# A change to a kernel

A Trainium2 kernel in Tile for eight cores. Each change is traced through the code before it is run; then its result is given, and at the end why.

## The inputs

From the reference program:

~~~python
D_MODEL = 1024
BATCH = 1
SEQ = 1024
DEPTH = 2
GRID_W = 64
N_MIXERS = 2
NA_HEADS = 16
NA_HEAD_DIM = D_MODEL // NA_HEADS
NA_KH = 8
NA_KW = 16
DA_HEADS = 8
DA_HEAD_DIM = D_MODEL // (2 * DA_HEADS)
Q_BLOCK = 128
T5_BUCKETS = 32
T5_MAX_DIST = 128
D_FF = 2816
CONV_WIDTH = 3
PLE_DIM = 256
N_NORMS = 5
N_A_LAYERS = (DEPTH + 1) // 2
N_B_LAYERS = DEPTH // 2
EPS = 1e-6
kernel_name = "hybrid_natten_diffattn_convglu_encoder"
_drawn_inputs = setup_float32
def setup_float32(seed: int = 0) -> dict:
    key = jax.random.key(0)
    ks = jax.random.split(key, 20)
    f32 = jnp.float32
    D, F = D_MODEL, D_FF
    nrm = lambda k, s: jax.random.normal(k, s, f32)
    return {
        'x': nrm(ks[0], (BATCH, SEQ, D)),
        'p': nrm(ks[1], (DEPTH, BATCH, SEQ, PLE_DIM)),
        'norm_g': 1.0 + 0.05 * nrm(ks[2], (DEPTH, N_NORMS, D)),
        'na_w_qkv': nrm(ks[3], (N_A_LAYERS, D, 3 * D)) * D ** -0.5,
        'na_rpb': 0.1 * nrm(ks[4], (N_A_LAYERS, NA_HEADS, 2 * NA_KH - 1, 2 * NA_KW - 1)),
        'na_w_o': nrm(ks[5], (N_A_LAYERS, D, D)) * D ** -0.5,
        'da_w_qkv': nrm(ks[6], (N_B_LAYERS, D, 3 * D)) * D ** -0.5,
        'da_lambda': 0.1 * nrm(ks[7], (N_B_LAYERS, 4, DA_HEAD_DIM)),
        'da_subln_g': 1.0 + 0.05 * nrm(ks[8], (N_B_LAYERS, 2 * DA_HEAD_DIM)),
        'da_w_o': nrm(ks[9], (N_B_LAYERS, D, D)) * D ** -0.5,
        't5_table': 0.1 * nrm(ks[10], (T5_BUCKETS, DA_HEADS)),
        'ffn_w_in': nrm(ks[11], (DEPTH, D, 2 * F)) * D ** -0.5,
        'ffn_conv_w': nrm(ks[12], (DEPTH, CONV_WIDTH, F)) * CONV_WIDTH ** -0.5,
        'ffn_conv_b': 0.02 * nrm(ks[13], (DEPTH, F)),
        'ffn_w_out': nrm(ks[14], (DEPTH, F, D)) * F ** -0.5,
        'ple_w_gate': nrm(ks[15], (DEPTH, D, D)) * D ** -0.5,
        'ple_w_proj': nrm(ks[16], (DEPTH, PLE_DIM, D)) * PLE_DIM ** -0.5,
    }
def setup_float32(seed=0):
    import zlib
    import numpy as np
    out = dict(_drawn_inputs(seed))
    spreads = {}
    factors = {'t5_table': 3.679, 'ffn_conv_b': 3.834}
    for name, (base, spread) in spreads.items():
        noise = np.random.default_rng([zlib.crc32(name.encode()), seed]).standard_normal(out[name].shape)
        drawn = base * np.exp(spread * noise) if base else spread * noise
        out[name] = __import__('jax').numpy.asarray(drawn.astype(out[name].dtype))
    for name, factor in factors.items():
        out[name] = (out[name] * factor).astype(out[name].dtype)
    return out
def setup_inputs():
    return {k: jnp.asarray(v).astype(jnp.bfloat16) for k, v in setup_float32(0).items()}
~~~

## The kernel

This version passes the check below. Parts that the changes do not touch are left out, as marked.

~~~python
from contextlib import ExitStack
import numpy as np
from concourse import bass, mybir
from concourse.libnrt import PhysicalAddress, get_dma_mask_from_physical, logical_to_physical_core_id
BF = mybir.dt.bfloat16
F32 = mybir.dt.float32
A = mybir.AluOpType
AF = mybir.ActivationFunctionType
GROUP = [list(range(8))]
D = 1024
NCH = 11
EPS = 1e-6
LAMBDA_INIT = 0.8 - 0.6 * float(np.exp(-0.3))
NEG = -1.0e30
T5_RUNS = [(-1023, 15), (-90, 14), (-63, 13), (-45, 12), (-31, 11), (-22, 10), (-15, 9), (-11, 8), (-7, 7),
           (-6, 6), (-5, 5), (-4, 4), (-3, 3), (-2, 2), (-1, 1), (0, 0), (1, 17), (2, 18), (3, 19), (4, 20),
           (5, 21), (6, 22), (7, 23), (8, 24), (12, 25), (16, 26), (23, 27), (32, 28), (46, 29), (64, 30), (91, 31)]
def input_shard_spec():
    c8 = ("core_a", "core_b", "hbm")
    return {
        "x": (None, c8, None),
        "p": (None, None, c8, None),
        "na_rpb": (None, c8, None, None),
        "t5_table": (None, c8),
        "ffn_conv_w": (None, None, "hbm"),
        "ffn_conv_b": (None, "hbm"),
        "ffn_w_out": (None, "hbm", None),
    }
def _np_bf16(a):
    import ml_dtypes
    return np.asarray(a, dtype=np.float32).astype(ml_dtypes.bfloat16)
def _onehot():
    oh = np.zeros((32, 2048), np.float32)
    ends = [r for r, _ in T5_RUNS[1:]] + [1024]
    for (s, b), e in zip(T5_RUNS, ends):
        oh[b, s + 1023:e + 1023] = 1.0
    return oh
def _mask():
    qc = 63 - np.arange(64)
    cs = np.clip(qc - 8, 0, 48)
    kc = np.arange(64)
    ok = (kc[None] >= cs[:, None]) & (kc[None] < cs[:, None] + 16)
    m = np.where(ok, 0.0, NEG).astype(np.float32)
    return np.concatenate([m, m], 0)
def kernel(tc, ins, outs):
# ... lines 46 to 52 left out
    rpb_s = nc.dram_tensor("rpb_s", [1, 1118], BF)
    t5_s = nc.dram_tensor("t5_s", [1, 2304], BF)
    with ExitStack() as es:
        cp = es.enter_context(tc.sbuf_pool(name="const", bufs=1))
# ... lines 57 to 60 left out
        st = es.enter_context(tc.sbuf_pool(name="stat", bufs=3))
        wqkv0 = cp.tile([128, 8, 3, 128], BF, name="wqkv0")
        wqkv1 = cp.tile([128, 8, 3, 128], BF, name="wqkv1")
        ident = cp.tile([128, 128], BF, name="ident")
        flip = cp.tile([128, 128], BF, name="flip")
        mask = cp.tile([128, 64], BF, name="mask")
        prm = [cp.tile([128, 128], BF, name=f"prm{l}") for l in range(2)]
        neghalf = cp.tile([128, 8], F32, name="neghalf")
        def load_prm(l, eng):
            eng.dma_start(out=prm[l][88:128, :], in_=ins["norm_g"][l].rearrange("n (k p) -> (n k) p", p=128))
            eng.dma_start(out=prm[l][0:33, :], in_=ins["ffn_conv_w"][l].rearrange("t (j p) -> (t j) p", p=128))
            eng.dma_start(out=prm[l][33:44, :], in_=ins["ffn_conv_b"][l].rearrange("(j p) -> j p", p=128))
        def load_qkv(w, src, j):
            nc.sync.dma_start(out=w[:, :, j, :],
                              in_=src[0, :, bass.ds(pid * 128 + j * 1024, 128)].rearrange("(k p) c -> p k c", p=128))
        wz = cp.tile([128, 128], BF, name="wz")
# ... lines 77 to 81 left out
        xres = ap_.tile([128, 1024], BF, name="xres", tag="xres")
        nc.sync.dma_start(out=xres[:], in_=x_d[0])
        ng0 = cp.tile([8, 128], BF, name="ng0")
# ... lines 85 to 93 left out
        tg = [wk.tile([128, 468], BF, name=f"tg{h}", tag="wT") for h in range(2)]
        te = cp.tile([128, 2, 14, 64], BF, name="te", tag="te")
        ti = [cp.tile([128, 9, 64], BF, name=f"ti{h}") for h in range(2)]
# ... lines 97 to 100 left out
        load_qkv(wqkv0, ins["na_w_qkv"], 2)
        nc.sync.dma_start(out=flip[:], in_=flip_d[:, :])
        def make_table(h):
            a = tg[h][:, 0:64]
            win = bass.AP(tensor=a.tensor, offset=a.offset, ap=[list(a.ap[0]), [31, 14], [1, 64]])
            nc.gpsimd.tensor_tensor(out=te[:, h], in0=win,
                                    in1=mask[:].unsqueeze(1).to_broadcast([128, 14, 64]), op=A.add)
        def make_table2(h):
            nc.gpsimd.tensor_copy(ti[h][:], te[:, h, 2:11, :])
            nc.gpsimd.memset(ti[h][64:128, 8, :], NEG)
            nc.gpsimd.memset(ti[h][0:64, 0, :], NEG)
        gb = [[None, None], [None, None]]
        def load_gb(l, after=None):
            for i, n in enumerate((1, 3)):
                g = cp.tile([128, 1024], BF, name=f"gb{l}{i}", tag=f"gb{i}")
                if after is not None:
                    nc.gpsimd.tensor_copy(g[0:1, 0:1], after)
                nc.sync.dma_start(out=g[:], in_=ins["norm_g"][l, n:n + 1, :].to_broadcast([128, 1024]))
                gb[l][i] = g
        def load_big(src, after=None, every=False):
            ts = []
            for q in range(4):
                t = wp.tile([128, 2, 1024], BF, name="wff", tag="wff")
                hold(t, after if q == 0 or every else None)
                nc.sync.dma_start(out=t[:], in_=src[256 * q:256 * (q + 1), :].rearrange("(k p) c -> p k c", p=128))
                ts.append(t)
            return ts
        def load_win(l, cols, after=None):
            t = wp.tile([128, 8, 256], BF, name="wff", tag="wff")
            hold(t, after)
            at = 0
            for c0, n in cols:
                nc.sync.dma_start(out=t[:, :, at:at + n],
                                  in_=ins["ffn_w_in"][l, :, bass.ds(par * 1408 + c0, n)]
                                  .rearrange("(k p) c -> p k c", p=128))
                at += n
            return t
        def load_wout(l, g, after=None):
            n = 2 if g < 5 else 1
            t = wp.tile([128, 2, 1024], BF, name="wff", tag="wff")
            hold(t, after)
            nc.sync.dma_start(out=t[:, 0:n, :], in_=ins["ffn_w_out"][l, 256 * g:256 * g + 128 * n, :]
                              .rearrange("(k p) c -> p k c", p=128))
            return t
        ORDER = (("v", 0), ("v", 1), ("v", 2), ("g", 0), ("g", 1), ("g", 2), ("v", 3), ("g", 3), ("v", 4), ("g", 4),
                 ("x", 5))
        def load_tail1(l, wo_src, after=None):
            w = {"val": {}, "gate": {}}
            w["wo"] = load_big(wo_src, after)
            w["proj"] = wp.tile([128, 2, 1024], BF, name="wff", tag="wff")
            nc.sync.dma_start(out=w["proj"][:], in_=ins["ple_w_proj"][l].rearrange("(k p) c -> p k c", p=128))
            w["p"] = cp.tile([128, 256], BF, name=f"p{l}", tag="p")
            nc.sync.dma_start(out=w["p"][:], in_=ins["p"][l, 0])
            return w
        def load_in(l, w, lo, hi, after=None):
            for kind, g in ORDER[lo:hi]:
                if kind == "x":
                    t = load_win(l, [(1280, 128), (2816 + 1280, 128)], after)
                    w["gate"][10], w["val"][10] = t[:, :, 0:128], t[:, :, 128:256]
                    continue
                t = load_win(l, [((2816 if kind == "v" else 0) + 256 * g, 256)], after)
                for i in range(2):
                    w["val" if kind == "v" else "gate"][2 * g + i] = t[:, :, i * 128:(i + 1) * 128]
        def hold(t, after):
            if after is not None:
                nc.gpsimd.tensor_copy(t[0:1, 0, 0:1], after)
        def load_tail2(l, w, after):
            w["out"] = [load_wout(l, g, after) for g in range(6)]
            w["plegate"] = load_big(ins["ple_w_gate"][l], after, True)
        S32 = 1.0 / 32.0
        def sq_act(src, acc, scale=S32):
            n = src.shape[-1]
            jk = wk.tile([128, 1024], BF, name="jkA", tag="jkA", bufs=1)
            nc.scalar.activation(jk[:, 0:n], src, AF.Square, scale=scale, accum_out=acc)
        def sq_dve(src, acc, scale, init):
            n = src.shape[-1]
            jk = ap_.tile([128, 1024], BF, name="jkD", tag="pp")
            nc.vector.tensor_tensor_reduce(out=jk[:, 0:n], in0=src, in1=src, scale=scale, scalar=init,
                                           op0=A.mult, op1=A.add, accum_out=acc)
        def pow_sum(a, b):
            w = a.shape[-1]
            s = st.tile([128, w], F32, name="psum_", tag=f"psum{w}")
            nc.gpsimd.tensor_tensor(out=s[:], in0=a, in1=b, op=A.add)
            r = st.tile([128, w], F32, name="prs", tag=f"prs{w}")
            nc.gpsimd.tensor_tensor(out=r[:], in0=s[:], in1=neghalf[:, 0:w], op=A.pow)
            return r
        def pow_eps(a, eps):
            w = a.shape[-1]
            s = st.tile([128, w], F32, name="psum_", tag=f"psum{w}")
            nc.gpsimd.tensor_scalar(out=s[:], in0=a, scalar1=eps, scalar2=None, op0=A.add)
            r = st.tile([128, w], F32, name="prs", tag=f"prs{w}")
            nc.gpsimd.tensor_tensor(out=r[:], in0=s[:], in1=neghalf[:, 0:w], op=A.pow)
            return r
        prmT = []
        def make_prm(l, pt):
            nc.tensor.transpose(pt[:, 0:128], prm[l][:], ident[:])
            t = cp.tile([128, 128], F32, name=f"prmT{l}")
            nc.vector.tensor_copy(t[:], pt[:, 0:128])
            prmT.append(t)
        def gcols(l, n, k, m=1):
            return prmT[l][:, 88 + n * 8 + k:88 + n * 8 + k + m]
        def hilo(r, w):
            hi = st.tile([128, w], BF, name="hi", tag=f"hi{w}")
            nc.vector.tensor_copy(hi[:], r)
            lo = st.tile([128, w], BF, name="lo", tag=f"lo{w}")
            nc.vector.tensor_tensor(out=lo[:], in0=r, in1=hi[:], op=A.subtract)
            return hi, lo
        def spread(dst, hi, lo, w):
            for t in range(w):
                for n, x in enumerate((hi, lo)):
                    nc.tensor.matmul(dst[:, t, :], lhsT=x[:, t:t + 1].to_broadcast([128, 128]), rhs=ident[:],
                                     start=(n == 0), stop=(n == 1))
        def rev(ap):
            return ap.rearrange("p (c j) -> p c j", j=128)[:, :, ::-1]
        def zero_q(QT):
            nc.gpsimd.memset(QT[64:128, 0, :], 0.0)
            nc.gpsimd.memset(QT[0:64, 1, :], 0.0)
        def evac_q(dst, pq, rb, kept):
            if kept:
                nc.gpsimd.tensor_tensor(out=dst.rearrange("p (c j) -> p c j", j=128), in0=rev(pq), in1=rev(rb),
                                        op=A.mult)
                return
            nc.vector.scalar_tensor_tensor(out=dst.rearrange("p (c j) -> p c j", j=128), in0=rev(pq), scalar=0.125,
                                           in1=rev(rb), op0=A.mult, op1=A.mult)
        def a2a(cc, sem, osend, orecv):
            inc = cc.remote_dma_broadcast_einops(orecv[:], osend[:], remote_sem=sem, rearrange="R p S f -> S p R f")
            cc.wait_inc(sem, inc, acquire=[orecv[:]])
        def swap(cc, sem, dst, src):
            for arm in tc.SwitchCoreId([mybir.EngineType.Pool], n=128):
                phys = arm.pa.phys
                pa = PhysicalAddress.from_phys(phys ^ 1)
                cc.remote_dma(dst, src, remote_sem=sem, pid=pa.pnc, routing_id=pa.rid,
                              dma_engine_mask=get_dma_mask_from_physical(phys, phys ^ 1))
            cc.wait_inc(sem, 16, acquire=[dst])
        def gather(cc, sem, dst, src):
            inc = cc.remote_dma_broadcast_einops(dst, src, remote_sem=sem, repeat="R p f -> S p R f")
            cc.wait_inc(sem, inc, acquire=[dst])
# ... lines 238 to 250 left out
        def recv_bufs(l):
            b = {}
            b["o"] = ap_.tile([128, 8, 128], BF, name=f"orecv{l}", tag="orecv")
            b["h2"] = ap_.tile([128, 8, 130], BF, name=f"h2P{l}", tag="h2P")
            b["y"] = [ap_.tile([128, 512], BF, name=f"yr{l}{n}", tag=f"yr{n}") for n in range(2)]
            b["every"] = ap_.tile([128, 10, 16], BF, name=f"every{l}")
            nc.gpsimd.memset(b["every"][:], 0.0)
            return b, [b["o"][:], b["h2"][:], b["y"][0][:], b["y"][1][:], b["every"][:]]
        def warm(p, n):
            for _ in range(n):
                nc.tensor.matmul(p[:, 0:512], lhsT=wz[:], rhs=wz[:].unsqueeze(1).to_broadcast([128, 4, 128]),
                                 start=True, stop=True)
        oh = cp.tile([128, 512], BF, name="oh")
        lam = cp.tile([128, 4, 64], BF, name="lam")
        sg = cp.tile([128, 1], BF, name="sg")
        def load_late(after):
            load_in(0, W0, 10, 11, after)
            for j in range(3):
                nc.gpsimd.tensor_copy(wqkv1[0:1, 0, j, 0:1], after)
                load_qkv(wqkv1, ins["da_w_qkv"], j)
            load_prm(1, nc.sync)
            for q in range(4):
                nc.sync.dma_start(out=t5[32 * q:32 * q + 32, q:q + 1], in_=ins["t5_table"][:, :])
                nc.sync.dma_start(out=oh[32 * q:32 * q + 32, :], in_=onehot_d[:, 512 * q:512 * q + 512])
            nc.sync.dma_start(out=lam[:], in_=ins["da_lambda"].rearrange("o a d -> o (a d)").to_broadcast([128, 256]))
            nc.sync.dma_start(out=sg[:], in_=ins["da_subln_g"].rearrange("o d -> d o"))
        class Nat:
            def __init__(self, c, ps):
                self.c, self.ps = c, ps
                if c < 2:
                    self.r0, self.nr, self.joff = 0, 8, 6 - 2 * c
                elif c >= 6:
                    self.r0, self.nr, self.joff = 8, 8, 14 - 2 * c
                else:
                    self.r0, self.nr, self.joff = 2 * c - 4, 9, None
                self.nk, self.k0 = self.nr * 64, self.r0 * 64
                self.S, self.sb, self.nm, self.E, self.pt, self.PT = [[None, None] for _ in range(6)]
            def scores(self, h):
                c, nk, k0 = self.c, self.nk, self.k0
                self.S[h] = self.ps.tile([128, 576], F32, name="S", tag="S", bufs=2)
                for n0 in range(0, nk, 512):
                    n1 = min(nk, n0 + 512)
                    nc.tensor.matmul(self.S[h][:, n0:n1], lhsT=QT[:, h, c * 128:(c + 1) * 128],
                                     rhs=KT[:, k0 + n0:k0 + n1], start=True, stop=True)
            def mx(self, h):
                nk = self.nk
                bias = ti[h][:] if self.joff is None else te[:, h, self.joff:self.joff + 8, :]
                self.sb[h] = wk.tile([128, 576], F32, name="sb", tag="sb1")
                self.nm[h] = st.tile([128, 1], F32, name="nm", tag="nm")
                nc.vector.tensor_tensor_reduce(out=self.sb[h][:, 0:nk], in0=self.S[h][:, 0:nk],
                                               in1=bias.rearrange("p r c -> p (r c)"), scale=-1.0, scalar=3.0e38,
                                               op0=A.add, op1=A.min, accum_out=self.nm[h][:])
            def exp(self, h):
                nk = self.nk
                E = wk.tile([128, 640], BF, name="E", tag="h", bufs=4)
                if nk % 128:
                    nc.gpsimd.memset(E[:, 576:640], 0.0)
                nc.scalar.activation(E[:, 0:nk], self.sb[h][:, 0:nk], AF.Exp, bias=self.nm[h][:], scale=-1.0)
                self.E[h] = E
            def turn(self, h):
                nk, E = self.nk, self.E[h]
                self.pt[h] = pt = self.ps.tile([128, 640], BF, name="pt", tag="pt", bufs=2)
                for j in range((nk + 64) // 128):
                    nc.tensor.transpose(pt[:, j * 128:(j + 1) * 128], E[:, j * 128:(j + 1) * 128], ident[:])
            def copy(self, h, cpy):
                nk, pt = self.nk, self.pt[h]
                self.PT[h] = PT = wk.tile([128, 5, 128], BF, name="PT", tag="PT")
                n = (nk + 64) // 128
                cpy(PT[:, 0:n, :], pt[:, 0:n * 128])
            def values(self, between=lambda: None):
                nk, k0 = self.nk, self.k0
                self.po = po = self.ps.tile([128, 512], F32, name="po", tag="po", bufs=2)
                for h in range(2):
                    if h:
                        between()
                    PT = self.PT[h]
                    n = (nk + 64) // 128
                    for j in range(n):
                        nc.tensor.matmul(po[:, h * 65:(h + 1) * 65], lhsT=PT[:, j, :],
                                         rhs=V[:, k0 // 128 + j, h * 65:(h + 1) * 65], start=(j == 0),
                                         stop=(j == n - 1))
            def recip(self):
                self.pv = po = self.po[:, 0:130].rearrange("p (h d) -> p h d", h=2)
                self.rr = rr = st.tile([128, 2], F32, name="rr", tag="rr")
                nc.vector.reciprocal(out=rr[:].unsqueeze(2), in_=po[:, :, 64:65])
            def norm(self):
                po, rr = self.pv, self.rr
                self.o = wk.tile([128, 128], BF, name="o", tag="o")
                nc.vector.tensor_tensor(out=self.o[:].rearrange("p (h d) -> p h d", h=2),
                                        in0=po[:, :, 0:64],
                                        in1=rr[:].unsqueeze(2).to_broadcast([128, 2, 64]), op=A.mult)
            def flip(self):
                nc.tensor.matmul(self.po[:, 256:384], lhsT=self.o[:], rhs=flip[:], start=True, stop=True)
            def send(self):
                nc.scalar.copy(osend[:, self.c, :], self.po[:, 256:384])
        def project_kq(pk, pq, alloc, w, xg, rg, KT, QT, order, keep, qs=range(4)):
            rb = ap_.tile([128, 1024], F32, name="rb", tag="xB") if 3 in qs else None
            P = {1: pk, 0: pq}
            def mm(q, kk, j, half):
                k = 2 * q + kk
                nc.tensor.matmul(P[j][half][:], lhsT=w[:, k, j, :],
                                 rhs=xg[:, q, 4 * half:4 * half + 4, kk * 128:(kk + 1) * 128],
                                 start=(k == 0), stop=(k == 7))
            for q in qs:
                if q == 3:
                    hi, lo = hilo(rg, 8)
                    je = st.tile([128, 1], F32, name="je", tag="sqr", bufs=1)
                    nc.scalar.activation(je[:], lo[:, 0:1], AF.Exp)
                    for half in range(2):
                        rbp = alloc("rbp")
                        spread(rbp[:].rearrange("p (t q) -> p t q", t=4), hi[:, 4 * half:4 * half + 4],
                               lo[:, 4 * half:4 * half + 4], 4)
                        nc.scalar.copy(rb[:, half * 512:(half + 1) * 512], rbp[:])
                    for j, half in order:
                        for kk in range(2):
                            mm(q, kk, j, half)
                else:
                    for kk in range(2):
                        for j, half in order:
# ... lines 370 to 372 left out
            src = {x: P[x[0]][x[1]][:] for x in order}
            def scale(x):
                j, half = x
                s = slice(half * 512, (half + 1) * 512)
                eng = nc.gpsimd if x in keep else nc.vector
                if j == 1:
                    eng.tensor_tensor(out=KT[:, s], in0=src[x], in1=rb[:, s], op=A.mult)
                    return
                for h in range(2):
                    p = slice(h * 64, (h + 1) * 64)
                    evac_q(QT[p, h, s], src[x][p], rb[p, s], x in keep)
            for x in keep:
                t = wk.tile([128, 512], F32, name="raw", tag="t2")
                nc.scalar.activation(t[:], src[x], AF.Copy, scale=1.0 if x[0] else 0.125)
                src[x] = t[:]
            for x in order:
                if x not in keep:
                    scale(x)
            return scale
        def project_v(pv, ts, w, xg):
            for t in ts:
                for k in range(8):
                    nc.tensor.matmul(pv[t // 4][:, t % 4, :], lhsT=xg[:, k // 2, t, k % 2 * 128:k % 2 * 128 + 128],
                                     rhs=w[:, k, 2, :], start=(k == 0), stop=(k == 7))
        def scale_v(pv, V, rg, heads):
            n = 128 // heads
            out = V[:, :, 0:128] if heads == 1 else V[:]
            out = out.rearrange("p t (h d) -> p t h d", h=heads)[:, :, :, 0:n]
            src = [p[:].rearrange("p t (h d) -> p t h d", h=heads) for p in pv]
            for h in range(heads):
                nc.vector.tensor_tensor(out=out[:, 0:4, h], in0=src[0][:, :, h],
                                        in1=rg[:, 0:4].unsqueeze(2).to_broadcast([128, 4, n]), op=A.mult)
            for t in range(4, 8):
                nc.scalar.activation(out[:, t], src[1][:, t - 4], AF.Copy, scale=rg[:, t:t + 1])
        ALL = {mybir.EngineType.PE, mybir.EngineType.Activation, mybir.EngineType.DVE, mybir.EngineType.Pool}
        QT = ap_.tile([128, 2, 1024], BF, name="QT", tag="xC")
        KT = ap_.tile([128, 1024], BF, name="KT", tag="KT")
        V = ap_.tile([128, 8, 130], BF, name="V", tag="V")
        osend = ap_.tile([128, 8, 128], BF, name="osend0", tag="osend")
        h0T = ap_.tile([128, 8, 128], BF, name="h0T", tag="h1T")
        xg0 = b16.tile([128, 4, 8, 256], BF, name="xg0", tag="b16")
        rg0_ = ap_.tile([128, 8, 1], F32, name="rg0")
# ... lines 415 to 420 left out
        with tc.psum_pool(name="psA", bufs=2, reuse_waits="tile") as ps:
            def ft(name="f"):
                return ps.tile([128, 512], F32, name=name, tag="f", bufs=6)
            def trt(name="tr"):
                return ps.tile([128, 1024], BF, name=name, tag="tr", bufs=2)
# ... lines 426 to 428 left out
            je0 = st.tile([128, 1], F32, name="je0", tag="st1", bufs=1)
# ... lines 430 to 432 left out
            g0T = st.tile([128, 8], F32, name="g0T", tag="g0T", bufs=1)
# ... lines 434 to 440 left out
            ss0 = st.tile([128, 1], F32, name="ss0", tag="sqr", bufs=1)
            sq_act(xres[:], ss0[:])
            for q in range(4):
                k = 2 * q
                src = pts[q // 2][:, q % 2 * 256:q % 2 * 256 + 256]
                if q % 2 == 0:
                    nc.vector.tensor_tensor(out=h0T[:, k:k + 2, :], in0=src.rearrange("p (k t) -> p k t", k=2),
                                            in1=g0T[:, k:k + 2].unsqueeze(2).to_broadcast([128, 2, 128]), op=A.mult)
                else:
                    for i in range(2):
                        nc.scalar.activation(h0T[:, k + i, :], src[:, i * 128:(i + 1) * 128], AF.Copy,
                                             scale=g0T[:, k + i:k + i + 1])
                if q == 2:
                    rown0 = pow_eps(ss0[:], EPS)
                    gather(cc0, cc0.sems[9], rg0_[:], rown0[:])
                gather(cc0, cc0.sems[5 + q], xg0[:, q], h0T[:, k:k + 2, :].rearrange("p k t -> p (k t)"))
            make_prm(0, ps.tile([128, 1024], BF, name="prp", tag="f", bufs=6))
# ... lines 458 to 466 left out
            t5 = cp.tile([128, 4], BF, name="t5")
# ... lines 468 to 471 left out
        with tc.psum_pool(name="psB", bufs=2, reuse_waits="tile") as ps:
            N_ = [Nat(c, ps) for c in range(8)]
            pv = [ps.tile([128, 4, 128], F32, name="pv", tag="po", bufs=2) for _ in range(2)]
# ... lines 475 to 492 left out
            N_[1].mx(1)
            N_[0].copy(0, nc.vector.tensor_copy)
            N_[1].exp(1)
            N_[0].copy(1, nc.scalar.copy)
            scale_v(pv, V, rg0, 2)
            for h in range(2):
                N_[2].scores(h)
            N_[0].values()
            for c in range(2, 10):
                d = N_[c] if c < 8 else None
                b = N_[c - 1] if c < 9 else None
                a = N_[c - 2] if c > 1 else None
                if c == 2:
                    b.turn(0)
# ... lines 507 to 511 left out
                if b:
                    b.copy(0, nc.vector.tensor_copy)
                    if c == 8:
                        idle = ps.tile([128, 576], F32, name="S", tag="S", bufs=2)
                        warm(idle, 2)
                    b.turn(1)
                    if c < 8:
                        b.copy(1, nc.scalar.copy)
                if a:
                    a.norm()
                if c == 8:
                    b.copy(1, nc.vector.tensor_copy)
                if c < 7:
                    N_[c + 1].scores(0)
# ... lines 526 to 529 left out
                if a:
                    a.flip()
                if d:
                    d.turn(0)
                if b:
                    b.values(lambda: warm(idle, 2) if c == 8 else None)
                if c < 7:
                    N_[c + 1].scores(1)
                if d:
                    d.exp(1)
                if a:
                    a.send()
        TT = cp.tile([128, 1920], BF, name="TT", tag="te")
        lamn = cp.tile([128, 1], F32, name="lamn")
        subg = cp.tile([128, 1], F32, name="subg")
        def layer1_prep(pt, y):
            make_prm(1, pt)
            brow = cp.tile([128, 4, 4], BF, name="brow")
            for n in range(4):
                nc.tensor.matmul(y[:, n * 4:n * 4 + 4], lhsT=oh[:, n::4], rhs=t5[:], start=True, stop=True)
            nc.vector.tensor_copy(brow[:].rearrange("p q n -> p n q"),
                                  y[:, 0:16].rearrange("p (n q) -> p n q", n=4))
            nc.sync.dma_start(out=t5_s[0, 0:2048].rearrange("(q p n) -> p q n", q=4, n=4), in_=brow[:])
            nc.sync.dma_start(out=TT[:], in_=bass.AP(tensor=t5_s, offset=0, ap=[[1, 128], [1, 1920]]))
            sl_ = st.tile([128, 2], F32, name="sl", tag="sl", bufs=1)
            lj = wk.tile([128, 64], F32, name="lj", tag="lj", bufs=1)
            for i in range(2):
                nc.vector.tensor_tensor_reduce(out=lj[:], in0=lam[:, 2 * i, :], in1=lam[:, 2 * i + 1, :], scale=1.0,
                                               scalar=0.0, op0=A.mult, op1=A.add, accum_out=sl_[:, i:i + 1])
            el = st.tile([128, 2], F32, name="el", tag="s4", bufs=1)
            nc.scalar.activation(el[:], sl_[:], AF.Exp)
            nc.vector.tensor_tensor(out=lamn[:], in0=el[:, 1:2], in1=el[:, 0:1], op=A.subtract)
            nc.vector.tensor_scalar(out=lamn[:], in0=lamn[:], scalar1=-LAMBDA_INIT, scalar2=None, op0=A.add)
            nc.vector.tensor_scalar(out=subg[:], in0=sg[:], scalar1=1.0 - LAMBDA_INIT, scalar2=None, op0=A.mult)
        PARTS = (slice(0, 512), slice(512, 768), slice(768, 1024))
        class Tail:
            def __init__(self, l, W, osend, res, cc, sems, B, ps):
                self.l, self.W, self.osend, self.res0 = l, W, osend, res
                self.cc, self.sems, self.B, self.ps = cc, sems, B, ps
            def a(self, name="a"):
                return self.ps.tile([128, 512], F32, name=name, tag="a", bufs=3)
            def b(self, name="b"):
                return self.ps.tile([128, 512], F32, name=name, tag="b", bufs=3)
            def tr(self, name="tr"):
                return self.ps.tile([128, 1024], BF, name=name, tag="tr", bufs=2)
            def p_turn(self):
                W = self.W
                self.pT = wk.tile([128, 2, 128], BF, name="pT", tag="pT", bufs=1)
                pt = self.tr()
                for k in range(2):
                    nc.tensor.transpose(pt[:, k * 128:(k + 1) * 128], W["p"][:, k * 128:(k + 1) * 128], ident[:])
                nc.vector.tensor_copy(self.pT[:], pt[:, 0:256])
            def p_mult(self):
                self.py = [self.b() for _ in range(2)]
                for n in range(2):
                    for k in range(2):
                        nc.tensor.matmul(self.py[n][:], lhsT=self.pT[:, k, :],
                                         rhs=self.W["proj"][:, k, n * 512:(n + 1) * 512],
                                         start=(k == 0), stop=(k == 1))
            def p_out(self):
                self.pp = ap_.tile([128, 1024], BF, name="pp", tag="pp")
                for n in range(2):
                    nc.scalar.activation(self.pp[:, n * 512:(n + 1) * 512], self.py[n][:], AF.Copy, scale=0.5)
            def begin(self, res, ssr):
                self.tmp = wk.tile([128, 1024], BF, name="tmp", tag="sb1")
                self.sy, self.s1, self.s2 = [st.tile([128, 3], F32, name=f"sn{i}", tag=f"sn{i}", bufs=1) for i in range(3)]
                self.res, self.ssr = res, ssr
            def part(self, i, y, g):
# ... lines 598 to 600 left out
                if i:
                    self.squares(i - 1)
                nc.vector.tensor_tensor(out=self.tmp[:, s], in0=y[:, 0:n], in1=g[:, s], op=A.mult)
                jk = wk.tile([128, 512], BF, name="jkP", tag="sb1")
                nc.vector.tensor_tensor_reduce(out=jk[:, 0:n], in0=self.res[:, s], in1=self.tmp[:, s], scale=2.0 / D,
                                               scalar=0.0, op0=A.mult, op1=A.add, accum_out=self.s1[:, i:i + 1])
                add = nc.gpsimd.tensor_tensor
                if i == 0:
                    hs = st.tile([128, 4], F32, name="hs", tag="hs", bufs=1)
                    self.h1, self.h2, self.hy, self.he = [hs[:, i:i + 1] for i in range(4)]
                elif i == 1:
                    add(out=self.hy, in0=self.sy[:, 0:1], in1=self.sy[:, 1:2], op=A.add)
                    nc.gpsimd.tensor_scalar(out=self.he, in0=self.hy, scalar1=EPS, scalar2=None, op0=A.add)
                else:
                    self.r = pow_sum(self.he, self.sy[:, 2:3])
                    add(out=self.h1, in0=self.s1[:, 0:1], in1=self.s1[:, 1:2], op=A.add)
                    add(out=self.h2, in0=self.s2[:, 0:1], in1=self.s2[:, 1:2], op=A.add)
                    self.squares(2)
            def squares(self, i):
                sq_act(self.tmp[:, PARTS[i]], self.s2[:, i:i + 1])
            def total(self):
                r = self.r
                tt = st.tile([128, 4], F32, name="tt", tag="tt", bufs=2)
                a, b, c, d = [tt[:, i:i + 1] for i in range(4)]
                add = nc.vector.tensor_tensor
                add(out=a, in0=self.h2, in1=self.s2[:, 2:3], op=A.add)
                add(out=b, in0=self.h1, in1=self.s1[:, 2:3], op=A.add)
                nc.vector.scalar_tensor_tensor(out=c, in0=a, scalar=r[:], in1=b, op0=A.mult, op1=A.add)
                nc.vector.scalar_tensor_tensor(out=d, in0=c, scalar=r[:], in1=self.ssr, op0=A.mult, op1=A.add)
                return d
            def add(self, outt, res, s):
                nc.vector.scalar_tensor_tensor(out=outt[:, s], in0=self.tmp[:, s], scalar=self.r[:], in1=res[:, s],
                                               op0=A.mult, op1=A.add)
            def project(self):
                l, W, B = self.l, self.W, self.B
# ... lines 636 to 639 left out
                hO = ap_.tile([128, 8, 130], BF, name=f"h2O{l}", tag="h2O")
                nc.gpsimd.memset(hO[:, :, 0:1], 0.0)
                nc.gpsimd.memset(hO[:, :, 129:130], 0.0)
                x1 = ap_.tile([128, 1024], F32, name=f"x1{l}", tag=("xA", "xB")[l])
                self.x1, self.hO = x1, hO
                res = self.res0
                ssr = st.tile([128, 1], F32, name="ssr", tag="ssr", bufs=1)
                sqr = st.tile([128, 1], F32, name="sqr", tag="sqr", bufs=1)
# ... lines 648 to 651 left out
                if l == 1:
                    resb = wk.tile([128, 1024], BF, name="resb", tag="h", bufs=4)
# ... lines 654 to 664 left out
                r2 = st.tile([128, 1], F32, name="r2", tag="r2", bufs=1)
                nc.gpsimd.tensor_tensor(out=r2[:], in0=self.ss1, in1=neghalf[:, 0:1], op=A.pow)
                self.add(x1, res, PARTS[0])
                d0 = wk.tile([128, 128], BF, name="d0", tag="d", bufs=4)
                nc.vector.tensor_scalar(out=d0[:], in0=ident[:], scalar1=r2[:], scalar2=None, op0=A.mult)
                d1 = wk.tile([128, 128], BF, name="d1", tag="d", bufs=4)
                nc.vector.tensor_scalar(out=d1[:], in0=ident[:], scalar1=r2[:], scalar2=self.r[:], op0=A.mult,
                                        op1=A.mult)
                pts = [self.ps.tile([128, 512], F32, name="hT_", tag="tr", bufs=2) for _ in range(2)]
                pts = [pts[0], pts[1], self.a("hT_"), self.a("hT_")]
# ... lines 675 to 684 left out
            def evac2(self, pt, l, norm, k, dst):
                if k % 4 == 0:
                    for i in range(2):
                        nc.scalar.activation(dst(k + i, 1), pt[:, i * 128:(i + 1) * 128].unsqueeze(1), AF.Copy,
                                             scale=gcols(l, norm, k + i))
                else:
                    nc.vector.tensor_tensor(out=dst(k, 2), in0=pt[:, 0:256].rearrange("p (k t) -> p k t", k=2),
                                            in1=gcols(l, norm, k, 2).unsqueeze(2).to_broadcast([128, 2, 128]),
                                            op=A.mult)
            def share(self):
                l, hO, hP, every = self.l, self.hO, self.B["h2"], self.B["every"]
                edges = ap_.tile([128, 16], BF, name=f"edges{l}")
# ... lines 697 to 709 left out
            def ffn(self):
# ... lines 711 to 713 left out
                def do_val(g, sides):
                    if g not in vals:
                        vals[g] = self.a("pv")
                    v = vals[g][:].rearrange("p (i s t) -> p i s t", i=2, s=2)
                    for i in range(2 if g < 5 else 1):
                        for s in sides:
                            for k in range(8):
                                nc.tensor.matmul(v[:, i, s, :], lhsT=W["val"][2 * g + i][:, k, :],
                                                 rhs=(hO, hP)[s][:, k, 1:129], start=(k == 0), stop=(k == 7))
                gv = ap_.tile([128, NCH, 2, 128], BF, name="gv", tag="gv")
                P = prmT[l]
# ... lines 725 to 735 left out
                jg = st.tile([128, 1], F32, name="jg", tag="sqr", bufs=1)
                nc.scalar.activation(jg[:], self.ssr[:], AF.Gelu_apprx_tanh)
                def finish(g, t2):
                    n = 2 if g < 5 else 1
                    ge = wk.tile([128, 2, 2, 128], BF, name="ge", tag="ge")
                    nc.scalar.activation(ge[:, 0:n], t2[:, 0:n], AF.Gelu_apprx_tanh)
                    v = vals[g][:].rearrange("p (i s t) -> p i s t", i=2, s=2)
                    nc.vector.tensor_tensor(out=gv[:, 2 * g:2 * g + n], in0=v[:, 0:n], in1=ge[:, 0:n], op=A.mult)
                for g in range(6):
                    n = 2 if g < 5 else 1
                    t2 = wk.tile([128, 2, 2, 128], F32, name="t2", tag="t2")
                    for i in range(n):
                        j = 2 * g + i
                        pg = self.b("pg") if j % 5 < 3 else self.ps.tile([128, 512], F32, name="pg", tag="tr", bufs=2)
# ... lines 750 to 754 left out
                        t0 = wk.tile([128, 2, 128], F32, name="t0", tag="t0")
                        nc.scalar.activation(t0[:], pg[:, :, 1:129], AF.Identity, scale=P[:, 11 + j:12 + j],
                                             bias=P[:, 33 + j:34 + j])
                        t1 = wk.tile([128, 2, 128], F32, name="t1", tag="t1")
                        nc.vector.scalar_tensor_tensor(out=t1[:], in0=pg[:, :, 0:128], scalar=P[:, j:j + 1],
                                                       in1=t0[:], op0=A.mult, op1=A.add)
                        nc.vector.scalar_tensor_tensor(out=t2[:, i], in0=pg[:, :, 2:130],
                                                       scalar=P[:, 22 + j:23 + j], in1=t1[:], op0=A.mult, op1=A.add)
                    finish(g, t2)
                    if 1 < g < 5:
                        do_val(g + 1, (0, 1))
                def wout(py, side, s, js, stop):
                    for j in js:
                        nc.tensor.matmul(py[:, 0:s.stop - s.start], lhsT=gv[:, j, side, :],
                                         rhs=W["out"][j // 2][:, j % 2, s],
                                         start=(j == 0), stop=(stop and j == NCH - 1))
                xh = ap_.tile([128, 1024], F32, name=f"xh{l}", tag="xC")
                nc.vector.tensor_tensor(out=xh[:], in0=x1[:], in1=self.pp[:], op=A.add)
                ys = [ap_.tile([128, 512], BF, name=f"ys{l}{n}", tag=f"ys{n}") for n in range(2)]
# ... lines 774 to 777 left out
                for n in range(2):
                    nc.scalar.copy(ys[n][:], yP[n][:])
                    swap(self.cc, self.sems[3 + n], B["y"][n][:], ys[n][:])
                g = gb[l][1]
                x1b = wk.tile([128, 1024], BF, name="x1b", tag="h", bufs=4)
                nc.vector.tensor_copy(x1b[:], x1[:])
                h4T = ap_.tile([128, 8, 128], BF, name=f"h4T{l}", tag="hkT")
                x2p = ap_.tile([128, 1024], F32, name=f"x2{l}", tag=("xB", "xA")[l])
# ... lines 786 to 793 left out
                pts = [self.ps.tile([128, 512], F32, name="xT", tag="tr", bufs=2) for _ in range(2)]
# ... lines 795 to 799 left out
                dr = wk.tile([128, 128], BF, name="dr", tag="o")
                nc.vector.tensor_scalar(out=dr[:], in0=ident[:], scalar1=self.r[:], scalar2=None, op0=A.mult)
                ss2 = self.total()
                for k in range(8):
# ... lines 804 to 807 left out
                s4 = st.tile([128, 1], F32, name="s4", tag="s4", bufs=1)
                nc.gpsimd.tensor_scalar(out=s4[:], in0=ss2, scalar1=4.0, scalar2=None, op0=A.mult)
                r4 = st.tile([128, 1], F32, name="r4", tag="r4", bufs=1)
                nc.gpsimd.tensor_tensor(out=r4[:], in0=s4[:], in1=neghalf[:, 0:1], op=A.pow)
# ... lines 812 to 814 left out
            def ple(self, q, h4T, r4, x2p, dst):
# ... lines 816 to 820 left out
                th = wk.tile([128, 256], BF, name="th", tag="t0")
                nc.scalar.activation(th[:], y[:, 0:256], AF.Tanh, scale=r4[:])
                u = wk.tile([128, 256], BF, name="u", tag="t1")
                nc.vector.tensor_tensor(out=u[:], in0=th[:], in1=self.pp[:, s], op=A.mult)
                nc.vector.tensor_tensor(out=dst, in0=u[:], in1=x2p[:, s], op=A.add)
                if q < 2:
                    self.add(x2p, self.xh, PARTS[q + 1])
                return u
        osend1 = ap_.tile([128, 8, 128], BF, name="osend1", tag="osend")
        KT1 = ap_.tile([128, 1024], BF, name="KT1", tag="KT")
        V1 = ap_.tile([128, 8, 130], BF, name="V1", tag="V")
        h1T = ap_.tile([128, 8, 128], BF, name="h1T", tag="h1T")
        W1 = {}
        with tc.psum_pool(name="psT0", bufs=1, reuse_waits="tile") as ps:
            T = Tail(0, W0, osend, xres, cc0, cc0.sems, B0, ps)
# ... lines 836 to 839 left out
            xg = b16.tile([128, 4, 8, 256], BF, name="xg", tag="b16")
            fin = b16.tile([128, 4, 8, 256], BF, name="fin", tag="b16")
            rg3 = ap_.tile([128, 8, 1], F32, name="rg")
# ... lines 843 to 846 left out
            xb3 = wk.tile([128, 1024], BF, name="xb3", tag="h", bufs=4)
            x3 = ap_.tile([128, 1024], F32, name="x30", tag="xA")
            ss4 = st.tile([128, 4], F32, name="ssq", tag="ss4")
            us = []
            def turn_out(q):
                s = slice(q * 256, (q + 1) * 256)
                pt = T.tr()
                for i in range(2):
                    k = 2 * q + i
                    nc.tensor.transpose(pt[:, i * 128:(i + 1) * 128], xb3[:, k * 128:(k + 1) * 128], ident[:])
                for i in range(2):
                    k = 2 * q + i
                    nc.scalar.activation(h1T[:, k, :], pt[:, i * 128:(i + 1) * 128], AF.Copy, scale=gcols(1, 0, k))
                gather(cc, cc.sems[q], xg[:, q], h1T[:, 2 * q:2 * q + 2, :].rearrange("p k t -> p (k t)"))
                sq_act(xb3[:, s], ss4[:, q:q + 1])
                nc.vector.tensor_tensor(out=x3[:, s], in0=us[q][:], in1=x2p[:, s], op=A.add)
            for q in range(5):
                if q < 4:
                    us.append(T.ple(q, h4T, r4, x2p, xb3[:, q * 256:(q + 1) * 256]))
                if q == 2:
                    QT1 = ap_.tile([128, 2, 1024], BF, name="QT1", tag="xC")
                if q == 4:
                    pq = [T.a("pq"), T.ps.tile([128, 512], F32, name="pq1", tag="tr", bufs=2)]
# ... lines 870 to 875 left out
            st1 = st.tile([128, 1], F32, name="st1", tag="st1", bufs=1)
# ... lines 877 to 882 left out
        with tc.psum_pool(name="psI", bufs=1, reuse_waits="tile") as ps:
            class Dif:
                def __init__(self, i):
                    self.i = i
                    self.S, self.sb, self.nm = [None, None], [None, None], [None, None]
                    self.E, self.dg, self.sm = [None, None], [None, None], [None, None]
                def scores(self, m):
                    i = self.i
                    self.S[m] = ps.tile([128, 1024], F32, name="S", tag="S", bufs=2)
                    for n in range(2):
                        nc.tensor.matmul(self.S[m][:, n * 512:(n + 1) * 512],
                                         lhsT=QT1[:, m, i * 128:(i + 1) * 128],
                                         rhs=KT1[:, n * 512:(n + 1) * 512], start=True, stop=True)
                def mx(self, m):
                    i = self.i
                    self.sb[m] = wk.tile([128, 1024], F32, name="sb1", tag="sb1")
                    self.nm[m] = st.tile([128, 1], F32, name="nm", tag="nm")
                    nc.vector.tensor_tensor_reduce(out=self.sb[m][:], in0=self.S[m][:],
                                                   in1=TT[:, 896 - 128 * i:1920 - 128 * i], scale=-1.0, scalar=3.0e38,
                                                   op0=A.add, op1=A.min, accum_out=self.nm[m][:])
                def exp(self, m):
                    e = wk.tile([128, 1024], BF, name="e", tag="h", bufs=4)
                    sm = st.tile([128, 1], F32, name="sm", tag="sm")
                    nc.scalar.activation(e[:], self.sb[m][:], AF.Exp, bias=self.nm[m][:], scale=-1.0, accum_out=sm[:])
                    self.E[m], self.sm[m] = e, sm
                def diag(self, m):
                    r = st.tile([128, 1], F32, name="r", tag="r")
                    nc.vector.reciprocal(out=r[:], in_=self.sm[m][:])
                    d = wk.tile([128, 128], BF, name="d", tag="d", bufs=4)
                    eng = nc.vector if self.i == 7 and m == 1 else nc.gpsimd
                    if m == 0:
                        eng.tensor_scalar(out=d[:], in0=flip[:], scalar1=r[:], scalar2=None, op0=A.mult)
                    else:
                        eng.tensor_scalar(out=d[:], in0=flip[:], scalar1=r[:], scalar2=lamn[:], op0=A.mult,
                                          op1=A.mult)
                    self.dg[m] = d
                def combine(self, ms=(0, 1)):
                    if 0 in ms:
                        self.pw = [ps.tile([128, 4, 128], F32, name=f"pw{h}", tag=f"pw{h}") for h in range(2)]
                    for m in ms:
                        for j in range(8):
                            nc.tensor.matmul(self.pw[j // 4][:, j % 4, :], lhsT=self.E[m][:, j * 128:(j + 1) * 128],
                                             rhs=self.dg[m][:], start=(m == 0 and j % 4 == 0),
                                             stop=(m == 1 and j % 4 == 3))
                    self.wT = wk.tile([128, 8, 128], BF, name="wT", tag="wT")
                def copy(self, eng, half):
                    s = slice(half * 4, half * 4 + 4)
                    (nc.scalar.copy if eng == "a" else nc.vector.tensor_copy)(self.wT[:, s], self.pw[half][:])
                def values(self):
                    if self.i < 7:
                        self.po = ps.tile([128, 128], F32, name="po", tag="po")
                    else:
                        self.po = ps.tile([128, 1024], F32, name="S", tag="S", bufs=2)[:, 0:128]
                    for j in range(8):
                        nc.tensor.matmul(self.po[:], lhsT=self.wT[:, j, :], rhs=V1[:, j, 0:128], start=(j == 0),
                                         stop=(j == 7))
                def square(self):
                    self.ss = st.tile([128, 1], F32, name="sso", tag="sso")
                    sq_act(self.po[:], self.ss[:], float(128 ** -0.5))
                    self.r = pow_eps(self.ss[:], EPS)
                def norm(self):
                    self.o = wk.tile([128, 128], BF, name="o", tag="o")
                    nc.vector.tensor_scalar(out=self.o[:], in0=self.po[:], scalar1=self.r[:], scalar2=None, op0=A.mult)
                def turn(self):
                    if self.i < 7:
                        self.pot = ps.tile([128, 128], BF, name="pot", tag="pot")
                    else:
                        self.pot = ps.tile([128, 2048], BF, name="S", tag="S", bufs=2)[:, 0:128]
                    nc.tensor.transpose(self.pot[:], self.o[:], ident[:])
                def send(self):
                    nc.vector.tensor_scalar(out=osend1[:, self.i, :], in0=self.pot[:], scalar1=subg[:], scalar2=None,
                                            op0=A.mult)
            D_ = [Dif(i) for i in range(8)]
            pv = [ps.tile([128, 4, 128], F32, name=f"pv{h}", tag=("po", "pot")[h]) for h in range(2)]
# ... lines 957 to 973 left out
            for i in range(1, 8):
# ... lines 975 to 983 left out
                d.diag(0)
                if i < 7:
                    D_[i + 1].scores(1)
                    D_[i + 1].mx(0)
                if i > 1:
                    D_[i - 2].square()
                if i < 6:
                    D_[i + 2].scores(0)
                d.exp(1)
                if i == 7 or i % 2 == 0:
                    D_[i - 1].copy("v", 0)
                else:
                    D_[i - 1].copy("a", 0)
                D_[i - 1].copy("a", 1)
                d.diag(1)
                if i > 1:
                    D_[i - 2].norm()
                    D_[i - 2].turn()
                if i == 7:
                    d.combine()
                D_[i - 1].values()
            D_[7].copy("v", 0)
            D_[7].copy("a", 1)
            D_[5].send()
            D_[6].square()
# ... lines 1009 to 1013 left out
            warm(ps.tile([128, 512], F32, name="pw0", tag="pw0"), 4)
# ... lines 1015 to 1017 left out
        with tc.psum_pool(name="psT1", bufs=1, reuse_waits="tile") as ps:
            T = Tail(1, W1, osend1, x3, cc, cc.sems[5:10], B1, ps)
            T.project()
            h4T, r4, x2p = T.ffn()
            xf = ap_.tile([128, 1024], BF, name="xf", tag="xres")
# ... lines 1023 to 1026 left out
            with tc.If(pid == 0):
                for own, q in ((1, 0), (1, 1), (0, 0), (1, 2), (0, 1), (1, 3), (0, 2), (0, 3)):
                    s = slice(q * 256, (q + 1) * 256)
                    if own:
                        nc.sync.dma_start(out=out[0, 0:128, s], in_=xf[:, s])
                    else:
                        nc.sync.dma_start(out=out[0, 128:1024, s].rearrange("(r p) f -> p r f", p=128),
                                          in_=fin[:, q, 1:8])
# ... lines 1035 to 1037 left out
~~~

## The check

Each version is built for the chip and then run in the instruction-level simulator with its race detector on. The run must end, and the outputs must be finite and agree with the reference within bounds. A version can fail by a data race, a semaphore race, a deadlock, NaN or inf, wrong values, a read of memory that it has not written, or a refusal by the build. The simulator fills memory that was never written with NaN and refuses most reads of bytes that still belong to an earlier tile. Tile gives a tile its slot at its first write; tiles of one tag take their slots in the order in which the code first writes them, while other ready work may be reordered; a deadlock over slots is found when the kernel is built.

## Change 1, to the kernel above

~~~diff
--- before.py
+++ after.py
@@ -542,6 +542,7 @@
         TT = cp.tile([128, 1920], BF, name="TT", tag="te")
         lamn = cp.tile([128, 1], F32, name="lamn")
         subg = cp.tile([128, 1], F32, name="subg")
+        flam = cp.tile([128, 128], BF, name="flam")
         def layer1_prep(pt, y):
             make_prm(1, pt)
             brow = cp.tile([128, 4, 4], BF, name="brow")
@@ -560,6 +561,7 @@
             nc.scalar.activation(el[:], sl_[:], AF.Exp)
             nc.vector.tensor_tensor(out=lamn[:], in0=el[:, 1:2], in1=el[:, 0:1], op=A.subtract)
             nc.vector.tensor_scalar(out=lamn[:], in0=lamn[:], scalar1=-LAMBDA_INIT, scalar2=None, op0=A.add)
+            nc.gpsimd.tensor_scalar(out=flam[:], in0=flip[:], scalar1=lamn[:], scalar2=None, op0=A.mult)
             nc.vector.tensor_scalar(out=subg[:], in0=sg[:], scalar1=1.0 - LAMBDA_INIT, scalar2=None, op0=A.mult)
         PARTS = (slice(0, 512), slice(512, 768), slice(768, 1024))
         class Tail:
@@ -906,15 +908,10 @@
                     nc.scalar.activation(e[:], self.sb[m][:], AF.Exp, bias=self.nm[m][:], scale=-1.0, accum_out=sm[:])
                     self.E[m], self.sm[m] = e, sm
                 def diag(self, m):
-                    r = st.tile([128, 1], F32, name="r", tag="r")
-                    nc.vector.reciprocal(out=r[:], in_=self.sm[m][:])
+                    r = self.sm[m]
                     d = wk.tile([128, 128], BF, name="d", tag="d", bufs=4)
                     eng = nc.vector if self.i == 7 and m == 1 else nc.gpsimd
-                    if m == 0:
-                        eng.tensor_scalar(out=d[:], in0=flip[:], scalar1=r[:], scalar2=None, op0=A.mult)
-                    else:
-                        eng.tensor_scalar(out=d[:], in0=flip[:], scalar1=r[:], scalar2=lamn[:], op0=A.mult,
-                                          op1=A.mult)
+                    eng.tensor_tensor(out=d[:], in0=(flip, flam)[m][:], in1=r[:].to_broadcast([128, 128]), op=A.divide)
                     self.dg[m] = d
                 def combine(self, ms=(0, 1)):
                     if 0 in ms:
~~~

### Trace

1. Hunks, in order.
 - Hunk 1 adds `flam = cp.tile([128, 128], BF, name="flam")`, a const-pool tile with its own tag and 256 bytes per partition.
 - Hunk 2 adds, in `layer1_prep`, one GpSimd `tensor_scalar` that reads `flip` and `lamn` and writes `flam`.
 - Hunk 3 drops the tile `r` (stat pool, tag "r") and its VectorE reciprocal. `diag` now divides `flip` or `flam` by `sm[m]` broadcast to [128, 128]. GpSimd runs this, or VectorE for i = 7, m = 1. Tags touched are "sm" (bufs 3) and "d" (bufs 4).

2. Is `flam` written from complete data? The writer reads `lamn` after `nc.vector.tensor_scalar(out=lamn[:], in0=lamn[:], scalar1=-LAMBDA_INIT, ...)`, so it takes the final value, exp2 - exp1 - 0.3555. Tile tracks the VectorE-to-GpSimd dependency and emits the wait. `flip` was filled by `nc.sync.dma_start(out=flip[:], in_=flip_d[:, :])` and sits in the const pool under its own tag. Inside `layer1_prep` the name `flip` is the outer tile; the method `Nat.flip` is a class attribute and does not shadow it.

3. Who writes `flam` before `diag(1)` reads it? Only `layer1_prep`. Its call is in left-out lines, but the same function writes `lamn`, `TT` and `subg`. `Dif.mx` reads `TT`, and the old `diag(1)` read `lamn`, so the call precedes them in the code. `flam[:]` is written over all 128 columns, so no NaN fill remains.

4. Is the algebra equal? Old m = 0: flip * (1/sm); new: flip / sm. Old m = 1: flip * (1/sm) * lamn; new: (flip * lamn) / sm. The index `(flip, flam)[m]` picks `flip` at m = 0 and `flam` at m = 1. `sm` is the accumulated sum of exp(nm - sb): `sb` is the negated score and `nm` its minimum, so the largest term is exp(0) = 1 and the sum lies between 1 and 1024. No divisor is zero. Off-anti-diagonal entries are 0/sm = 0, or -0 when `lamn` is negative, which adds nothing.

5. Does the extra rounding matter? `flam` holds lamn in bf16, a relative error of at most 2^-9, about 0.2 percent of the second map's weight. The quotient is then rounded to bf16, as the old `d` already was. The error is the size of one more bf16 rounding on one term, beside `E`, `wT` and `o`, all bf16. The bounds are unknown, but nothing here is amplified sharply.

6. Are the operands legal? All are SBUF, so GpSimd meets no PSUM. `r[:]` is a [128, 1] fp32 tile, and `to_broadcast([128, 128])` has the same form as `x[:, t:t + 1].to_broadcast([128, 128])` in `spread`. Mixed bf16 and fp32 inputs occur in `xh`. The i = 7 VectorE case has both inputs starting at partition 0, so the Trainium skill's different-quadrant hang does not arise. Is `A.divide` accepted? The skill describes divide stages in the VectorE ALU used by Reciprocal; it does not list GpSimd's tensor-tensor ops, though `A.pow` runs there on two tensors. This remains a residual build risk without evidence of failure.

7. What goes with the removed reciprocal? Its wait on the ScalarE accumulator moves to the divide, which Tile derives from reading `sm`. The `sm` slot is now released by the GpSimd divide rather than by VectorE. With bufs 3: exp(0) of block 0, exp(1) of block 0 and exp(0) of block 1 fill slots 0, 1, 2; exp(1) of block 1 needs slot 0, released by diag(0) of block 0. In the middle trip i = 4, `d.diag(0)` precedes `d.exp(1)` and `d.diag(1)` follows, so each reuse waits on a divide traced several steps earlier. At i = 7 the last divide is on VectorE, after exp(1).

8. Can that close a slot cycle? GpSimd divide n also needs a "d" slot, freed by the matmuls of a combine two blocks back. Those matmuls read earlier `E` and `d` tiles only, and write `pw0` and `pw1`, whose slots the copies of the block before free. `square` adds a ScalarE-to-GpSimd edge from block i - 2. Every edge points backward in the code, and the "r" slot edges are gone. Part of the loop (975 to 983) is unseen; the visible order shows no forward edge.

9. Does the new GpSimd instruction stall anything? It waits for `lamn`, hence for the `el` exponential and the `lam` load, all traced before it. No later GpSimd work feeds those. Space grows by 256 bytes per partition less the "r" slots; the total cannot be formed because the pool openings are left out.

10. Forecast: a pass. The riskiest new access is the read of `flam` in `diag(1)`, closed by the full-width write in `layer1_prep` after the final `lamn`. The remaining doubt is the builder's acceptance of divide on GpSimd and VectorE, followed by space and then the bf16 lambda.

Verdict before the run: it passes the check (chance of passing: 72 in 100).

### Result

The version was refused by the build.

~~~text
AssertionError: tensor_tensor on nc.gpsimd: divide with in0 dt.bfloat16, in1 dt.float32 and out dt.bfloat16 has no Pool-engine datapath: with a floating-point out the Pool engine runs only pow, or add, subtract and mult on floating-point inputs (neuron-cc: NCC_IBIR766 "the Pool engine only supports pow/add/subtract/mult for float TensorTensor", or NCC_IXCG966 / NCC_IXCG083 when in0 is a 32- or 64-bit integer); use nc.vector.tensor_tensor
~~~

## Trying a fix

Steps 6 and 10 left divide on GpSimd as an open doubt; the message settles it. With a floating-point output, the Pool engine's `tensor_tensor` runs only pow, add, subtract and mult. The new `eng.tensor_tensor(..., op=A.divide)` has bf16 in0 (`flip` or `flam`), fp32 in1 (`sm`) and bf16 out (`d`), exactly the reported dtypes. `eng` is `nc.gpsimd` except at i = 7, m = 1, so 15 of the 16 divides go there. The old `diag` gave GpSimd only mult. A repair that keeps the divide needs an engine that divides. VectorE, which the message names, keeps the dropped reciprocal and the folded `flam`; restoring the reciprocal would undo the change. The printed Pool `tensor_tensor` calls otherwise use add, mult and pow, and `flam` is written by a `tensor_scalar` mult.

~~~diff
--- before.py
+++ after.py
@@ -911,6 +911,6 @@
                     r = self.sm[m]
                     d = wk.tile([128, 128], BF, name="d", tag="d", bufs=4)
-                    eng = nc.vector if self.i == 7 and m == 1 else nc.gpsimd
-                    eng.tensor_tensor(out=d[:], in0=(flip, flam)[m][:], in1=r[:].to_broadcast([128, 128]), op=A.divide)
+                    nc.vector.tensor_tensor(out=d[:], in0=(flip, flam)[m][:], in1=r[:].to_broadcast([128, 128]),
+                                            op=A.divide)
                     self.dg[m] = d
                 def combine(self, ms=(0, 1)):
~~~

All 16 divides now run on VectorE, so the Pool refusal cannot recur. VectorE already waited for `sm` here through the old reciprocal. Its new wait is for a "d" slot, freed by matmuls of a combine two blocks back, whose inputs are earlier in the code, so no slot cycle is visible. No tile is added. Left are the bf16 rounding of lambda, the unseen lines 975 to 983, and a fault hidden by the early refusal; all look small. Chance of passing: 87 in 100.

The patched version stopped with an error in the simulator.

~~~text
concourse.bass_interp.WorkerFailure: Worker process crashed during simulation: 1 (exit code 1), 2 (exit code 1), 3 (exit code 1), 4 (exit code 1), 5 (exit code 1), 6 (exit code 1), 7 (exit code 1), 8 (exit code 1)
Worker 1 raised NotImplementedError: DVE TensorTensor wait:S[Activation_88]>=111 out=[dt.bfloat16@d_2378_set:[[128, 128], [1, 128]]] in=[dt.bfloat16@flip_115_set:[[128, 128], [1, 128]], dt.float32@sm_2314_set:[[1, 128], [0, 128]]] op=AluOpType.divide  update:S[DVE_88]++1 layer=timed_kernel: divide has no VectorE implementation on trn2 (neuron-cc rejects it); use GpSimd
(The other workers' errors are in this exception's `raised`, and on stderr.)
~~~

### A second try, on top of the first

The first cause held for GpSimd, but its patch fell short: the build refusal is gone, and the new message says that divide has no VectorE implementation on trn2. The stopped instruction has bf16 `flip` as in0, so it is a `diag(0)`, and fp32 `sm` with step 0 as in1: the moved divide itself. GpSimd `tensor_tensor` was refused for the same dtypes, so the `A.divide` line is the fault. The repair must supply 1/sm from operations that run. Pool pow does: r = sm^-0.5 through `neghalf`, as for `r2`, and r * r = 1/sm. Then `tensor_scalar` multiplies `flip` or `flam` by r twice, the form the old m = 1 arm used. This keeps `flam` and leaves out the VectorE reciprocal. No other `A.divide` is printed.

~~~diff
--- before.py
+++ after.py
@@ -909,8 +909,10 @@
                     self.E[m], self.sm[m] = e, sm
                 def diag(self, m):
-                    r = self.sm[m]
+                    r = st.tile([128, 1], F32, name="r", tag="r")
+                    nc.gpsimd.tensor_tensor(out=r[:], in0=self.sm[m][:], in1=neghalf[:, 0:1], op=A.pow)
                     d = wk.tile([128, 128], BF, name="d", tag="d", bufs=4)
-                    nc.vector.tensor_tensor(out=d[:], in0=(flip, flam)[m][:], in1=r[:].to_broadcast([128, 128]),
-                                            op=A.divide)
+                    eng = nc.vector if self.i == 7 and m == 1 else nc.gpsimd
+                    eng.tensor_scalar(out=d[:], in0=(flip, flam)[m][:], scalar1=r[:], scalar2=r[:], op0=A.mult,
+                                      op1=A.mult)
                     self.dg[m] = d
                 def combine(self, ms=(0, 1)):
~~~

Every operation now has a printed twin in the passing kernel: fp32 pow with `neghalf` on GpSimd, and `tensor_scalar` with two fp32 pointer scalars on both engines. The sum `sm` is at least about 1, so pow is finite. Tag "r" returns with its old slots, leaving only 256 bytes for `flam` above the passing version. Its readers precede each reuse in the code. Left are the bf16 lambda, small beside the other bf16 roundings, and the GpSimd order. Chance of passing: 92 in 100.

The patched version passed the check.

The run confirms that pow followed by two multiplies by `r` passes the check; the patched version was not run on a chip. The patch cures the fault for the check. It keeps `flam` and the removal of the VectorE reciprocal, but gives up the divide, brings back the "r" tile and adds a GpSimd pow per `diag`. At i = 7, m = 1, VectorE now waits for that pow. That `neghalf` holds -0.5 rests on left-out lines.

## Why change 1 failed

Two rules decide the case, each from a message. For a floating-point output, a Pool `tensor_tensor` has no divide; on trn2, VectorE has none either. No schedule or input value enters into the first refusal. Before the change, a VectorE reciprocal and `tensor_scalar` multiplies kept `diag` clear of both rules.

On a chip. The build refuses this version, so no program exists and nothing reaches a chip.

The trace in hindsight. Step 6 went wrong. It asked "Is `A.divide` accepted?", named the risk, then set it down as "a residual build risk without evidence of failure" and moved on. It leaned on VectorE's divide stages for Reciprocal, which say nothing of Pool and, as the second message shows, do not give VectorE's own `tensor_tensor` a divide. It also leaned on `A.pow` running on Pool with two tensors, as though one unusual op vouched for another.

The printed code gave a warning: every `nc.gpsimd.tensor_tensor` in it uses add, mult or pow, and nothing in it before the change uses `A.divide`. Its reciprocals are separate `nc.vector.reciprocal` instructions. The code alone hints at the rules; the messages state them.

Step 10 did rank this doubt first among those left, for GpSimd and VectorE alike, but gave it too little weight. Step 5 also gives too small a bound, though this did not decide the case: bf16 has 8 significant bits, so rounding lambda to nearest can err by nearly 2^-8, about 0.4 percent, not 2^-9. Step 7's slot count holds: with three "sm" slots, block 1's second exp reuses the slot freed by block 0's first divide. In the patched version it is the GpSimd pow that frees that slot.

To carry over. When a change puts a new ALU op on `tensor_tensor`, check the op together with its dtypes against what the chosen engine supports. For a floating-point output the Pool engine's `tensor_tensor` runs only pow, or add, subtract and mult on floating-point inputs, and VectorE's `tensor_tensor` has no divide on trn2, so a divide becomes a reciprocal, or a pow, and a multiply.
